# A change to a kernel

A Trainium2 kernel in raw Bass. Each change is traced through the code before it is run; then its result is given, and at the end why.

## The inputs

From the reference program:

~~~python
D_MODEL = 1024
BATCH = 1
SEQ = 512
DEPTH = 1
MEM_LEN = 256
HEAD_DIM = 64
CONV_CH = D_MODEL // 4
ATTN_HEADS = (3 * D_MODEL // 4) // HEAD_DIM
ATTN_WIDTH = ATTN_HEADS * HEAD_DIM
MIX_WIDTH = CONV_CH + ATTN_WIDTH
IN_WIDTH = 2 * CONV_CH + 3 * ATTN_WIDTH
CONV_KERNEL = 31
DILATED_BRANCHES = ((128, 1), (512, 4), (2048, 16))
ROPE_THETA = 10000.0
MEM_HEADS = 4
MEM_HEAD_DIM = D_MODEL // MEM_HEADS
N_GROUPS = 4
EXPERTS_PER_GROUP = 8
N_EXPERTS = N_GROUPS * EXPERTS_PER_GROUP
TOP_K = 2
EXPERT_FF = D_MODEL // 2
DISPATCH_BLOCK = 256
NORM_EPS = 1e-6
LN_EPS = 1e-5
N_HEADS_ATTN = 8
D_ATTN = N_HEADS_ATTN * HEAD_DIM
Q_BLOCK = 128
D_SSM = D_MODEL // 2
SSM_GROUP = 16
N_SSM_GROUPS = D_SSM // SSM_GROUP
SSM_STATE = 64
DT_MIN = 1e-3
DT_MAX = 1e-1
N_EXPERT_GROUPS = 4
N_EXPERTS_2 = N_EXPERT_GROUPS * EXPERTS_PER_GROUP
D_EXPERT = D_MODEL // 4
D_IN_PROJ = 3 * D_ATTN + N_HEADS_ATTN + D_SSM + 2 * D_MODEL
EPS = 1e-6
NEG_INF = -1e30
_drawn_inputs = setup_inputs
def setup_inputs(seed=0):
    out = dict(first_inputs(seed))
    for name, value in second_inputs(seed + 1).items():
        if name != "x":
            out[name + "_2"] = value
    return out
def setup_inputs(seed=0):
    import zlib
    import numpy as np
    out = dict(_drawn_inputs(seed))
    spreads = {}
    factors = {'xattn_norm_g': 4.065,
     'mem_norm_g': 3.891,
     'b_router': 5.224,
     'norm_mix_g_2': 3.472,
     'q_norm_g_2': 8.0,
     'k_norm_g_2': 6.496,
     'ssm_A_re_2': 64.0,
     'ssm_B_re_2': 3.155,
     'ssm_B_im_2': 3.254,
     'b_router_group_2': 28.421,
     'b_router_expert_2': 17.942,
     'b_group': 3.398,
     'norm_ffn_g_2': 5.241}
    for name, (base, spread) in spreads.items():
        noise = np.random.default_rng([zlib.crc32(name.encode()), seed]).standard_normal(out[name].shape)
        drawn = base * np.exp(spread * noise) if base else spread * noise
        out[name] = __import__('jax').numpy.asarray(drawn.astype(out[name].dtype))
    for name, factor in factors.items():
        out[name] = (out[name] * factor).astype(out[name].dtype)
    return out
~~~

## The kernel

This version passes the check below. Parts that the changes do not touch are left out, as marked.

~~~python
import math
from contextlib import ExitStack
import numpy as np
import concourse.bass as bass
from concourse import mybir
P = 128
F32 = mybir.dt.float32
I32 = mybir.dt.int32
ACT = mybir.ActivationFunctionType
ALU = mybir.AluOpType
AX = mybir.AxisListType.X
D = 1024
SEQ = 512
T = SEQ // P
KD = D // P
MEM = 256
MT = MEM // P
CONV = 256
TAPS = 31
HEADS = 12
AW = 768
IN1 = 2816
MEM_HEADS = 4
# ... lines 24 to 32 left out
SS = 16
NU = 4
CH = 64
STEPS = SEQ // CH
PAIR = 512
RING = 4
EXPERT_RING = 6
WORK = 12288
PLACES1 = 9
PLACES2 = 18
EPS = 1e-6
# ... lines 44 to 72 left out
def shared_semaphores():
    shared = {}
    total = {}
    for tag, tiles in (("n1", 4), ("n4", 2), ("nm", 4), ("n5", 0), ("n6", 0), ("n7", 0), ("n9", 0)):
        names = (("sumsq", tiles), ("var", 1), ("rstd", 1), ("xn", tiles), ("turned", KD))
# ... lines 78 to 84 stand in the diff
            names = (("sumsq", 2 * T), ("var", T), ("rstd", T), ("xn", T), ("turned", T))
# ... lines 86 to 106 left out
    shared["x5_norm"] = ("a1_norm", HEADS * T * 2 // 3)
# ... lines 108 to 116 stand in the diff
            base += n
# ... lines 118 to 123 left out
    for what, family, first, n in (("lt", "sp_exp", 3, T), ("lsum", "k_done", 4, T), ("rowtok", "sp_ang", 1, 1),
                                   ("planned", "sp_tab", 1, 1)):
# ... lines 126 to 154 left out
def build(nc, a, out):
    es = ExitStack()
    with es:
# ... lines 158 to 160 left out
        def S(name):
            name = RECYCLED.get(name, name)
            name = SHARED.get(name, (name, 0))[0]
            if name not in sems:
                sems[name] = es.enter_context(nc.semaphore(name))
            return sems[name]
        def since(name):
            return SHARED.get(name, (name, 0))[1]
        ps = es.enter_context(nc.psum_tensor("ps", [P, 8, 512], F32))
        ring = sb("ring", [P, EXPERT_RING, KD * 512])
        spare = ring[:, RING:EXPERT_RING, :].rearrange("p a n -> p (a n)")
        kept = sb("kept", [P, 3 * T * D])
        x = kept[:, 0:T * D].rearrange("p (t n) -> p t n", t=T)
        hT = kept[:, T * D:2 * T * D].rearrange("p (k n) -> p k n", k=KD)
        xn = kept[:, 2 * T * D:3 * T * D].rearrange("p (t n) -> p t n", t=T)
        work = sb("work", [P, WORK])
# ... lines 177 to 179 left out
        junk = sb("junk", [P, D])
        junk2 = spare[:, 0:D]
        st = sb("st", [P, 64])
        halves = sb("halves", [P, 16])
        def col(name, i=0, n=1, p0=0, p1=P):
            return cols[p0:p1, COLS[name][0] + i:COLS[name][0] + i + n]
# ... lines 186 to 200 left out
        stage_n = {"pe": 0, "act": 0, "dve": 0}
        chain_n = {"act": 0, "dve": 0, "pool": 0}
        def end_stage(name, eng):
# ... lines 204 to 209 stand in the diff
            chain_n[name] += 1
            ins.then_inc(S(f"{name}_chain"), 1)
            eng.wait_ge(S(f"{name}_chain"), since(f"{name}_chain") + chain_n[name])
        def accumulate(out_, pairs):
            for i, (l, r) in enumerate(pairs):
                last = nc.tensor.matmul(out_, l, r, start=i == 0, stop=i == len(pairs) - 1)
            return last
# ... lines 217 to 221 left out
        def dense(name, w, c0, c1):
            chunks.append((name, w, c0, c1))
# ... lines 224 to 232 stand in the diff
        for nm in ("g0", "g1", "t0", "h0", "t1", "h1"):
            chunks.append((nm, None, 0, 0))
        dense("glu", a["w_glu_2"][0], 0, 512)
        for nm, c0 in (("q", 0), ("k", 512), ("v", 1024)):
# ... lines 237 to 246 left out
        for i, (nm, w, c0, c1) in enumerate(chunks):
# ... lines 248 to 252 left out
        def weight(nm):
            _, _, slot, kt, w, _ = place[nm]
            return ring[:, slot, 0:kt * w].rearrange("p (k n) -> p k n", k=kt)
        def arrived(pe, nm):
            part, _, slot, _, _, count = place[nm]
            pe.wait_ge(S(f"w_landed{int(part)}_{slot}"), since(f"w_landed{int(part)}_{slot}") + count)
# ... lines 259 to 300 left out
        def norm_act(tag, src, width, tiles, dst, gain, at=0, eps=EPS):
# ... lines 302 to 306 left out
        def transposed_act(tag, dst, gain, n=KD):
# ... lines 308 to 310 left out
        def norm_dve(tag, src, width, tiles, mid, dst, gain, at=0, eps=EPS):
# ... lines 312 to 320 left out
        def transposed_dve(tag, dst, gain, n=KD):
# ... lines 322 to 324 left out
        def norm_pool(tag, tiles, at=0):
            nc.gpsimd.wait_ge(S(tag + "_var"), since(tag + "_var") + 1)
            nc.gpsimd.tensor_tensor(st[:, 16 + at:16 + at + tiles], st[:, 8 + at:8 + at + tiles],
                                    halves[:, 0:tiles], ALU.pow).then_inc(S(tag + "_rstd"), 1)
# ... lines 329 to 345 left out
        k1 = A1.take(6, SEQ)
# ... lines 347 to 362 left out
            def L(i):
                link("dve", dve, i)
# ... lines 365 to 400 left out
                        pe.sem_inc(S("w_used0"), 1)
# ... lines 402 to 412 left out
                pe.sem_inc(S("w_used0"), 1)
# ... lines 414 to 421 left out
        def stage1_act(act):
# ... lines 423 to 447 left out
            for g in range(24):
# ... lines 449 to 454 left out
                elif g < 16:
# ... lines 456 to 461 left out
                    nc.scalar.copy(raw(f), ps[:, g % 6, :]).then_inc(S("raw_ready"), 1)
                    act.wait_ge(S("raw_ready"), f + 1)
                    act.sem_inc(S("g1_out"), 1)
# ... lines 465 to 476 stand in the diff
                                             ACT.Sigmoid).then_inc(S("ln_sig"), 1)
            end_stage("act", act)
        def stage1_dve(dve):
            def L(i):
                link("dve", dve, i)
            L(dve.memset(halves[:, :], -0.5))
            dve.sem_inc(S("halves_set"), 1)
# ... lines 484 to 563 left out
            dve.tensor_scalar(st[:, 32:36], st[:, 24:28], 1.0 / CONV, LN_EPS, ALU.mult, ALU.add).then_inc(S("ln_var"), 1)
            dve.wait_ge(S("ln_rstd"), 1)
# ... lines 566 to 571 stand in the diff
            L(dve.tensor_reduce(st[:, 24:28], jv, AX, ALU.add))
            dve.tensor_scalar(st[:, 32:36], st[:, 24:28], 1.0 / CONV, EPS, ALU.mult, ALU.add).then_inc(S("ln_var"), 1)
# ... lines 574 to 576 left out
        HEAD_SCALE = 0.125
        def ROT(f):
            return f + 1
        def stage1_pool(pool):
# ... lines 581 to 586 left out
            for f in range(12):
                pool.wait_ge(S("rot_c_ready"), f + 1)
                pool.wait_ge(S("swap_used"), f + 1)
                if f == 5:
                    pool.wait_ge(S("zeroed"), 16 * (STEPS - 1))
                dst = q1[:, f, :] if f < 6 else k1[:, f - 6, :]
                nc.gpsimd.tensor_tensor(dst, rot_c(f), rot_s(f), ALU.add).then_inc(S("rotated"), 1)
                pool.wait_ge(S("rotated"), ROT(f))
# ... lines 595 to 600 stand in the diff
        pr1 = lambda i: (junk2 if i % 4 < 2 else work[:, WORK - D:WORK])[:, (i % 2) * 512:(i % 2) * 512 + 512]
        pT1 = lambda hp: (spare[:, 2048:6144] if hp % 2 else kept[:, 2 * T * D:3 * T * D]).rearrange(
            "p (m c q) -> p m c q", m=2, c=4)
# ... lines 604 to 610 stand in the diff
# ... lines 611 to 614 left out
        def attn1_pe(pe):
# ... lines 616 to 621 left out
            def scores(i):
                if i >= 4:
                    pe.wait_ge(S("a1_masked"), since("a1_masked") + i - 2)
                for m in range(2):
                    h, t = head1(i + m)
                    r = slice(64 * m, 64 * m + 64)
                    nc.tensor.matmul(ps[:, (i + m) % 4, :], q1[r, h // 2, t * P:t * P + P], k1[r, h // 2, :],
                                     start=True, stop=True).then_inc(S("a1_scores"), 1)
# ... lines 630 to 642 stand in the diff
                j = i - 4
                if 0 <= j < N1:
# ... lines 645 to 653 left out
# ... lines 654 to 660 stand in the diff
                    pe.wait_ge(S("a1_pT"), since("a1_pT") + 8 * hp + 8)
                    if hp:
                        pe.wait_ge(S("a1_sq"), hp)
                        pe.wait_ge(S("a1_out"), since("a1_out") + hp)
                    for c in range(4):
                        for m in range(2):
                            last = nc.tensor.matmul(ps[64 * m:64 * m + 64, 6, :],
# ... lines 668 to 677 stand in the diff
            for i in range(N1 + 5):
                if i < N1:
# ... lines 680 to 684 left out
                    dve.tensor_tensor_reduce(out=sm(i), in0=ps[:, i % 4, :], in1=mask1[:, m0:m0 + SEQ], scale=-1.0,
                                             scalar=BIG, op0=ALU.add, op1=ALU.min,
                                             accum_out=nmax[:, i:i + 1]).then_inc(S("a1_masked"), 1)
# ... lines 688 to 692 left out
                if j >= 0:
                    hp, t, m = j // 8, j % 8 // 2, j % 2
                    dve.wait_ge(S("a1_turned"), since("a1_turned") + j + 1)
                    if hp >= 2 and j % 8 == 0:
# ... lines 697 to 715 stand in the diff
            dve.tensor_scalar(var1, var1, 1.0 / AW, EPS, ALU.mult, ALU.add).then_inc(S("nm_var"), 1)
            end_stage("dve", dve)
# ... lines 718 to 721 left out
        def attn1_act(act):
            for i in range(N1 + 8):
                if i < N1:
                    act.wait_ge(S("a1_masked"), since("a1_masked") + i + 1)
                    if i >= 4:
                        act.wait_ge(S("a1_turned"), since("a1_turned") + i - 3)
                    nc.scalar.activation(pr1(i), sm(i), ACT.Exp, bias=nmax[:, i:i + 1], scale=-1.0,
                                         accum_out=den[:, i:i + 1]).then_inc(S("a1_probs"), 1)
                j = i - 1
                if 0 <= j < N1 and by_act(j):
# ... lines 732 to 850 stand in the diff
            act.wait_ge(S("sp_ang"), 1)
            nc.scalar.activation(sc[:, 5:7, :], sc[:, 5:7, :], ACT.Sin).then_inc(S("sp_sin"), 1)
            act.wait_ge(S("sp_tab"), 1)
            nc.scalar.activation(tab_cs, tab_cs, ACT.Sin).then_inc(S("tab_sin"), 1)
        def s5_scalars_dve(dve):
            def L(i):
                link("dve", dve, i)
# ... lines 858 to 872 left out
            L(dve.tensor_tensor(v(9), v(7), v(8), ALU.subtract))
            full = [P, SS, CH]
# ... lines 875 to 881 stand in the diff
            for c in split_two_pi():
                L(dve.scalar_tensor_tensor(fl(ts), fl(turn), -c, fl(ts), ALU.mult, ALU.add))
# ... lines 884 to 889 left out
            dve.sem_inc(S("sp_tab"), 1)
# ... lines 891 to 926 left out
        def s5_matrices_pool(pool):
            done = [0]
            def op(ins):
                ins.then_inc(S("pool_chain"), 1)
                done[0] += 1
# ... lines 932 to 957 left out
            for u in range(8):
# ... lines 959 to 975 left out
# ... lines 976 to 994 stand in the diff
# ... lines 995 to 997 left out
                op(tt(G_tmp[:, 1], bi, aim, ALU.mult))
# ... lines 999 to 1011 stand in the diff
                for c in range(2):
                    pool.dma_start(Hq[:, :, c, :], by_quad(Hm)[:, q, :, 288 * c:288 * c + 256]).then_inc(S("hq_in"), 16)
            pool.wait_ge(S("ks_ready"), 8)
# ... lines 1015 to 1022 stand in the diff
# ... lines 1023 to 1041 left out
        def s5_kernel_dve(dve, q):
            dve.wait_ge(S("k_done"), q + 1)
            dve.tensor_copy(KS[:, q, 32:256], ps[:, 7, 32:256]).then_inc(S("ks_ready"), 1)
# ... lines 1045 to 1047 left out
        XSCALE = (D // MEM_HEADS) ** -0.5
        def xattn_pe(pe):
            pe.wait_ge(S("n5_hd"), since("n5_hd") + T)
# ... lines 1051 to 1056 stand in the diff
                    last.then_inc(S("q5_sum"), 1)
                pe.wait_ge(S("q5_sum"), since("q5_sum") + 4 * (c + 1))
                pe.sem_inc(S("w_used0"), 1)
            end_stage("pe", pe)
            for i in range(NX + 2):
                if i < NX:
# ... lines 1063 to 1069 stand in the diff
                    h = j // T
                    pe.wait_ge(S("x5_pT"), since("x5_pT") + j + 1)
# ... lines 1072 to 1078 stand in the diff
                j = i - 1
                if 0 <= j < NX:
# ... lines 1081 to 1084 left out
                        last = nc.tensor.transpose(ps[:, 2 + j % 2, m * P:m * P + P], pr(j)[:, m * P:m * P + P], ident[:, :])
# ... lines 1086 to 1095 stand in the diff
                    s5_turned_act(act, i - 1)
                if i < NX:
# ... lines 1098 to 1100 left out
                    nc.scalar.activation(pr(i)[:, 0:MEM], ps[:, i % 2, 0:MEM], ACT.Exp, bias=nmax[:, i:i + 1], scale=-1.0,
                                         accum_out=den[:, i:i + 1]).then_inc(S("x5_probs"), 1)
                if i >= 2 and (i - 2) % T == T - 1:
                    h = (i - 2) // T
                    for e in range(2):
                        act.wait_ge(S("x5_pv"), since("x5_pv") + 2 * h + e + 1)
                        nc.scalar.copy(hT[:, 2 * h + e, :], ps[:, 4 + e, :]).then_inc(S("x5_out"), 1)
            for b in range(2):
# ... lines 1109 to 1114 stand in the diff
                if j >= 0:
# ... lines 1116 to 1119 left out
                    dve.tensor_copy(pxT(h)[:, :, t * P:t * P + P],
                                    ps[:, 2 + j % 2, 0:MEM].rearrange("p (m q) -> p m q", m=MT)).then_inc(S("x5_pT"), 1)
# ... lines 1122 to 1159 left out
        def resnorm_pe(r, n, src, names, part, m=None):
            def turn(t):
# ... lines 1162 to 1168 stand in the diff
                turn_rows(t).then_inc(S(f"{n}_turned"), 1)
# ... lines 1170 to 1181 left out
            def lsum(t):
# ... lines 1183 to 1185 left out
                else:
# ... lines 1187 to 1196 stand in the diff
                        if m and b and t >= 2 and k == 1:
# ... lines 1198 to 1203 left out
                pe.wait_ge(S(r + "_sum"), since(r + "_sum") + T * (b + 1))
# ... lines 1205 to 1211 stand in the diff
                lsum(3)
# ... lines 1213 to 1281 left out
        def resnorm_pool(n, t0=0, t1=T):
            for t in range(t0, t1):
                nc.gpsimd.wait_ge(S(f"{n}_var"), since(f"{n}_var") + t + 1)
                nc.gpsimd.tensor_tensor(st[:, 16 + t:17 + t], st[:, 12 + t:13 + t], halves[:, 0:1], ALU.pow).then_inc(
                    S(f"{n}_rstd"), 1)
        def resnorm_dve(r, n, gain, m=None):
            dve = nc.vector
            def L(i):
                link("dve", dve, i)
# ... lines 1291 to 1324 left out
            def L(i):
                link("dve", dve, i)
# ... lines 1327 to 1373 left out
            def L(i):
                link("dve", dve, i)
# ... lines 1376 to 1431 left out
            def L(i):
                link("dve", dve, i)
# ... lines 1434 to 1567 left out
        def up_matmuls(dst, xT, view, ff, k0=0, k1=KD):
# ... lines 1569 to 1888 left out
        def over_sp(sp, m, wa, wb, wc, ff):
            sp.wait_ge(S(f"planned{m}"), since(f"planned{m}") + 1)
            pairs = sp.value_load(n_blk[0:1, 0:1], min_val=0, max_val=NOV // 2)
            with sp.Fori(0, NOV // 2) as i:
                with sp.If(i < pairs):
# ... lines 1894 to 1902 left out
                    for p in range(2):
# ... lines 1904 to 1906 left out
# ... lines 1907 to 1913 stand in the diff
            work[:, at:at + int(np.prod(shape))])
        xn_flat = xn[:, :, :].rearrange("p t n -> p (t n)")
# ... lines 1916 to 1965 left out
            def L(i):
                link("dve", dve, i)
# ... lines 1968 to 2104 left out
            def op(ins):
                ins.then_inc(S("s5_rot"), 1)
                n[0] += 1
                return n[0]
# ... lines 2109 to 2153 left out
                        last = nc.tensor.matmul(ps[:, 4 + f, :], weight("glu")[:, k, f * P:f * P + P], gl_a[:, k, :],
                                                start=k == 0, stop=k == NU - 1)
# ... lines 2156 to 2168 left out
            def L(i):
                link("dve", dve, i)
# ... lines 2171 to 2283 left out
            def L(i):
                link("dve", dve, i)
# ... lines 2286 to 2515 left out
        def _(sp):
# ... lines 2517 to 2526 left out
            for b in range(2):
                sp.wait_ge(S(f"g_out{b}"), 16 * SS // 2)
                sp.wait_ge(S(f"h_out{b}"), 16 * SS // 4)
# ... lines 2530 to 2534 left out
        def _(pe):
            pe.wait_ge(S("id_in"), 32)
# ... lines 2537 to 2543 stand in the diff
# ... lines 2544 to 2559 left out
# ... lines 2560 to 2566 stand in the diff
# ... lines 2567 to 2580 left out
# ... lines 2581 to 2587 stand in the diff
# ... lines 2588 to 2694 left out
~~~

## The check

Each version is built for the chip and then run in the instruction-level simulator with its race detector on. The run must end, and the outputs must be finite and agree with the reference within bounds. A version can fail by a data race, a semaphore race, a deadlock, NaN or inf, wrong values, a read of memory that it has not written, or a refusal by the build. The simulator fills memory that was never written with NaN and refuses most reads of bytes that still belong to an earlier tile.

## Change 1, to the kernel above

~~~diff
--- before.py
+++ after.py
@@ -78,7 +78,7 @@
         if tag == "n1":
             names = (("sumsq", T), ("var", T), ("rstd", T), ("xn", T), ("turned", T))
         if tag == "n4":
-            names = (("sumsq", MT), ("var", 1), ("rstd", 1), ("xn", MT), ("turned", 4))
+            names = (("sumsq", MT), ("var", 1), ("rstd", 1), ("xn", MT), ("turned", MT))
         if tag == "nm":
             names = (("sumsq", 1), ("var", 1), ("rstd", 1), ("xn", T), ("turned", 2))
         if not tiles:
@@ -108,9 +108,9 @@
     shared["x5_max"] = ("a1_sq", HEADS // 2)
     for t in range(T):
         shared[f"xback_{t}"] = (f"x_tile_{t}", 16)
-    for family, tags in (("sum", (("g1", 24), ("m4", 12), ("r3", 8), ("q5", 8), ("r5", 8), ("u", 4), ("glu", 4),
+    for family, tags in (("sum", (("g1", 24), ("m4", 16), ("r3", 8), ("q5", 8), ("r5", 8), ("u", 4), ("glu", 4),
                                   ("fox", 12), ("mx", 32), ("r8", 8))),
-                         ("out", (("g1", 24), ("m4", 12), ("fox", 12)))):
+                         ("out", (("g1", 24), ("m4", 22), ("fox", 12)))):
         base = 0
         for tag, n in tags:
             shared[f"{tag}_{family}"] = (f"dense_{family}", base)
@@ -204,6 +204,9 @@
             stage_n[name] += 1
             eng.drain().then_inc(S("stage_done"), 1)
             eng.wait_ge(S("stage_done"), 3 * stage_n[name])
+        def pass_stage(name, eng):
+            stage_n[name] += 1
+            eng.drain().then_inc(S("stage_done"), 1)
         def after_stage(eng, n):
             eng.wait_ge(S("stage_done"), 3 * n)
         def link(name, eng, ins):
@@ -224,9 +227,9 @@
         w_in = a["w_in"][0]
         for c in range(6):
             dense(f"in{c}", w_in, 512 * c, min(512 * c + 512, IN1))
-        for nm in ("w_xk", "w_xv", "w_out", "w_xq", "w_xo"):
-            for c in range(2):
-                dense(f"{nm}{c}", a[nm][0], 512 * c, 512 * c + 512)
+        for nm, c in (("w_xk", 0), ("w_xk", 1), ("w_xv", 0), ("w_out", 0), ("w_out", 1), ("w_xv", 1),
+                      ("w_xq", 0), ("w_xq", 1), ("w_xo", 0), ("w_xo", 1)):
+            dense(f"{nm}{c}", a[nm][0], 512 * c, 512 * c + 512)
         n_first = len(chunks)
         w2i = a["w_in_2"][0]
         dense("u", w2i, 1544, 2056)
@@ -465,12 +468,21 @@
                 else:
                     t, c = (g - 16) % T, (g - 16) // T
                     w = 512 if c == 0 else 256
+                    if g == 18:
+                        act.wait_ge(S("swap_used"), 12)
+                        act.dma_start(memx, a["mem"][0].rearrange("(t p) n -> p t n", p=P)).then_inc(S("mem_in"), 16)
                     nc.scalar.copy(v1[:, t, c * 512:c * 512 + w], ps[:, g % 6, 0:w]).then_inc(S("g1_out"), 1)
                     if g == 17:
                         act.wait_ge(S("conv_turned"), 1)
                         for i in range(2):
                             nc.scalar.copy(ctok[:, 2 * i:2 * i + 2, :],
                                            ps[:, 6 + i, :].rearrange("p (t n) -> p t n", t=2)).then_inc(S("ctok_in"), 1)
+                    if g == 19:
+                        act.wait_ge(S("mem_in"), 16)
+                        for t in range(MT):
+                            nc.scalar.activation(junk[:, :], memx[:, t, :], ACT.Square, accum_out=st[:, t:t + 1]).then_inc(
+                                S("n4_sumsq"), 1)
+                            act.wait_ge(S("n4_sumsq"), since("n4_sumsq") + t + 1)
                     if g == 20:
                         act.wait_ge(S("ln_done"), 1)
                         nc.scalar.activation(junk2[:, 0:1024], ctok[:, :, :].rearrange("p t n -> p (t n)"),
@@ -566,6 +578,11 @@
             L(dve.tensor_tensor(ctok[:, :, :], ctok[:, :, :], bc(st[:, 36:40]), ALU.mult))
             L(dve.tensor_tensor(ctok[:, :, :], ctok[:, :, :], rb("ln_g"), ALU.mult))
             dve.tensor_tensor(ctok[:, :, :], ctok[:, :, :], rb("ln_b"), ALU.add).then_inc(S("ln_done"), 1)
+            dve.wait_ge(S("n4_sumsq"), since("n4_sumsq") + MT)
+            dve.tensor_scalar(st[:, 8:8 + MT], st[:, 0:MT], 1.0 / D, EPS, ALU.mult, ALU.add).then_inc(S("n4_var"), 1)
+            dve.wait_ge(S("n4_rstd"), since("n4_rstd") + 1)
+            for t in range(MT):
+                dve.tensor_scalar(memx[:, t, :], memx[:, t, :], st[:, 16 + t:17 + t], None, ALU.mult).then_inc(S("n4_xn"), 1)
             dve.wait_ge(S("ln_sig"), 1)
             L(dve.tensor_tensor(ctok[:, :, :], ctok[:, :, :], jv, ALU.mult))
             L(dve.tensor_tensor(jv, ctok[:, :, :], ctok[:, :, :], ALU.mult))
@@ -595,6 +612,8 @@
             for i in range(2):
                 pool.wait_ge(S("ln_var"), i + 1)
                 nc.gpsimd.tensor_tensor(st[:, 36:40], st[:, 32:36], halves[:, 0:T], ALU.pow).then_inc(S("ln_rstd"), 1)
+                if i == 0:
+                    norm_pool("n4", MT)
         N1 = HEADS * T
         sm = lambda i: junk[:, (i % 2) * 512:(i % 2) * 512 + 512]
         pr = lambda i: junk2[:, (i % 2) * 512:(i % 2) * 512 + 512]
@@ -604,7 +623,35 @@
         sq1 = lambda hp: spare[:, 7168 + 512 * (hp % 2):7680 + 512 * (hp % 2)]
         var1, rstd1, sd1 = st[:, 56:60], st[:, 60:64], st[:, 24:28]
         memx = work[:, 9216:11264].rearrange("p (m n) -> p m n", m=MT)
-        memT = work[:, 4096:6144].rearrange("p (k n) -> p k n", k=KD)
+        memT = work[:, 9216:11264].rearrange("p (m k n) -> p m k n", m=MT, k=KD)
+        def kv(u):
+            at = (6144, 3072)[u // 2 % 2] + 512 * (u // 4) + 256 * (u % 2)
+            return work[:, at:at + 256]
+        kx = lambda f: kv(f)
+        vx = lambda m, f: kv(8 + 2 * (f // 2) + m)[:, P * (f % 2):P * (f % 2) + P]
+        def kv_products(u, dst, k0, k1):
+            for k in range(k0, k1):
+                if u < 8:
+                    last = nc.tensor.matmul(dst.rearrange("p (m n) -> p m n", m=MT),
+                                            weight(f"w_xk{u // 4}")[:, k, u % 4 * P:u % 4 * P + P], memT[:, :, k, :],
+                                            start=k == 0, stop=k == KD - 1)
+                else:
+                    c4, m = divmod(u - 8, MT)
+                    last = nc.tensor.matmul(dst, memT[:, m, k, :],
+                                            weight(f"w_xv{c4 // 2}")[:, k, c4 % 2 * 256:c4 % 2 * 256 + 256],
+                                            start=k == 0, stop=k == KD - 1)
+            if k1 == KD:
+                last.then_inc(S("m4_sum"), 1)
+        def kv_weights(pe, u):
+            if u:
+                pe.wait_ge(S("m4_sum"), since("m4_sum") + u)
+                pe.sem_inc(S("w_used0"), 1)
+            arrived(pe, ("w_xk0", "w_xk1", "w_xv0", "w_xv1")[u // 4])
+        def keep_kv(act, u, src):
+            act.wait_ge(S("m4_sum"), since("m4_sum") + u + 1)
+            nc.scalar.copy(kv(u), src).then_inc(S("m4_out"), 1)
+        KV_IN_LOOP = 13
+        loop_bank = ps[:, 7, 256:512]
         nmax = sb("nmax", [P, 64])
         den = sb("den", [P, 64])
         rden = sb("rden", [P, 64])
@@ -630,13 +677,19 @@
             def memory_turned():
                 for t in range(MT):
                     pe.wait_ge(S("n4_xn"), since("n4_xn") + t + 1)
-                pe.wait_ge(S("a1_masked"), since("a1_masked") + N1)
-                for k in range(KD):
-                    for t in range(MT):
-                        last = nc.tensor.transpose(ps[:, k // 2, (k % 2) * MEM + t * P:(k % 2) * MEM + t * P + P],
+                    for k in range(KD):
+                        last = nc.tensor.transpose(ps[:, 4 + 2 * t + k // 4, (k % 4) * P:(k % 4) * P + P],
                                                    memx[:, t, k * P:k * P + P], ident[:, :])
-                    if k % 2:
-                        last.then_inc(S("n4_turned"), 1)
+                    last.then_inc(S("n4_turned"), 1)
+            def projection(i):
+                u, q = divmod(i - 2, 4)
+                k0, k1 = (0, 0, 3, 6, KD)[q:q + 2] if u < KV_IN_LOOP - 1 else (0, 0, 4, KD)[q:q + 2]
+                if q == 0:
+                    pe.wait_ge(S("m4_out"), since("m4_out") + 4 + u)
+                if q == 1 and u % 4 == 0:
+                    kv_weights(pe, u)
+                if q:
+                    kv_products(u, loop_bank, k0, k1)
             pe.wait_ge(S("rotated"), ROT(11))
             scores(0)
             for i in range(N1 + 6):
@@ -654,7 +707,7 @@
                     last.then_inc(S("a1_turned"), 1)
                 if i % 2 == 0 and i + 2 < N1:
                     scores(i + 2)
-                if i == N1 + 4:
+                if i == 0:
                     memory_turned()
                 if i >= 13 and (i - 13) % 8 == 0:
                     hp = (i - 13) // 8
@@ -668,10 +721,16 @@
                                                     v1[:, c, (2 * hp + m) * 64:(2 * hp + m) * 64 + 64],
                                                     pT1(hp)[:, m, c, :], start=c == 0, stop=c == 3)
                     last.then_inc(S("a1_pv"), 1)
+                if 2 <= i < 1 + 4 * KV_IN_LOOP:
+                    projection(i)
                 if i >= 18 and (i - 18) % 8 == 0:
                     sums((i - 18) // 8)
+            pe.wait_ge(S("a1_masked"), since("a1_masked") + N1)
+            kv_products(KV_IN_LOOP, ps[:, 3, 0:256], 0, KD)
+            pe.wait_ge(S("m4_out"), since("m4_out") + 4 + KV_IN_LOOP)
             sums(5).then_inc(S("nm_sumsq"), 1)
-            end_stage("pe", pe)
+            pass_stage("pe", pe)
+            pe.wait_ge(S("a1_out"), since("a1_out") + HEADS // 2)
         def attn1_dve(dve):
             def L(i):
                 link("dve", dve, i)
@@ -697,19 +756,13 @@
                         dve.wait_ge(S("a1_pv"), since("a1_pv") + hp - 1)
                     dve.tensor_copy(pT1(hp)[:, m, :, t * P:t * P + P],
                                     ps[:, 4 + j % 2, :].rearrange("p (c q) -> p c q", c=4)).then_inc(S("a1_pT"), 1)
-                if i == 24:
-                    dve.wait_ge(S("n4_sumsq"), since("n4_sumsq") + MT)
-                    dve.tensor_scalar(st[:, 8:8 + MT], st[:, 0:MT], 1.0 / D, EPS, ALU.mult, ALU.add).then_inc(
-                        S("n4_var"), 1)
-                if i in (32, 36):
-                    t = (i - 32) // 4
-                    dve.wait_ge(S("n4_rstd"), since("n4_rstd") + 1)
-                    dve.tensor_scalar(memx[:, t, :], memx[:, t, :], st[:, 16 + t:17 + t], None, ALU.mult).then_inc(
-                        S("n4_xn"), 1)
-            for b in (1, 3):
-                dve.wait_ge(S("n4_turned"), since("n4_turned") + b + 1)
-                dve.tensor_tensor(memT[:, 2 * b:2 * b + 2, :], ps[:, b, :].rearrange("p (k n) -> p k n", k=2),
-                                  col("mem_g", 2 * b, 2).unsqueeze(2).to_broadcast([P, 2, MEM]), ALU.mult)
+                if i == 3:
+                    for b in (5, 6, 7):
+                        t, k = (b - 4) // 2, b % 2 * 4
+                        dve.wait_ge(S("n4_turned"), since("n4_turned") + t + 1)
+                        dve.tensor_tensor(memT[:, t, k:k + 4, :], ps[:, b, :].rearrange("p (k n) -> p k n", k=4),
+                                          col("mem_g", k, 4).unsqueeze(2).to_broadcast([P, 4, P]), ALU.mult).then_inc(
+                            S("m4_out"), 1)
             dve.wait_ge(S("nm_sumsq"), since("nm_sumsq") + 1)
             L(dve.tensor_reduce(var1.unsqueeze(2), ps[:, 7, 0:8 * T].rearrange("p (t n) -> p t n", t=T)[:, :, 0:HEADS // 2], AX,
                                 ALU.add))
@@ -732,119 +785,79 @@
                     act.wait_ge(S("a1_rden"), since("a1_rden") + j + 1)
                     nc.scalar.activation(pr1(j), pr1(j), ACT.Identity, scale=rden[:, j:j + 1]).then_inc(
                         S("a1_norm_act"), 1)
-                if i in (10, 11):
-                    t = i - 10
-                    if t == 0:
-                        act.wait_ge(S("mem_in"), 16)
-                    nc.scalar.activation(hT[:, 2 * t:2 * t + 2, :].rearrange("p a n -> p (a n)"), memx[:, t, :], ACT.Square,
-                                         accum_out=st[:, t:t + 1]).then_inc(S("n4_sumsq"), 1)
-                if i == 12:
-                    act.wait_ge(S("n4_sumsq"), since("n4_sumsq") + MT)
+                if i == 1:
+                    act.wait_ge(S("n4_turned"), since("n4_turned") + 1)
+                    for k in range(4):
+                        last = nc.scalar.activation(memT[:, 0, k, :], ps[:, 4, k * P:k * P + P], ACT.Identity,
+                                                    scale=col("mem_g", k))
+                    last.then_inc(S("m4_out"), 1)
+                if i >= 5 and i % 4 == 1 and (i - 5) // 4 < KV_IN_LOOP - 1:
+                    keep_kv(act, (i - 5) // 4, loop_bank)
+                if i == N1 + 6:
+                    keep_kv(act, KV_IN_LOOP - 1, loop_bank)
                 if i >= 15 and (i - 15) % 8 == 0:
                     hp = (i - 15) // 8
                     act.wait_ge(S("a1_pv"), since("a1_pv") + hp + 1)
                     nc.scalar.activation(sq1(hp), ps[:, 6, :], ACT.Square).then_inc(S("a1_sq"), 1)
                     nc.scalar.activation(hT[:, 2 + hp, :], ps[:, 6, :], ACT.Identity, scale=col("attn_out_g", hp)).then_inc(
                         S("a1_out"), 1)
-                if i == N1 + 6:
-                    for b in (0, 2):
-                        act.wait_ge(S("n4_turned"), since("n4_turned") + b + 1)
-                        for k in (2 * b, 2 * b + 1):
-                            nc.scalar.activation(memT[:, k, :], ps[:, b, (k % 2) * MEM:(k % 2) * MEM + MEM], ACT.Identity,
-                                                 scale=col("mem_g", k))
+            keep_kv(act, KV_IN_LOOP, ps[:, 3, 0:256])
+            nc.scalar.activation(sc[:, 0, :], col("log_dt", 0, SS), ACT.Exp).then_inc(S("sp_exp"), 1)
             end_stage("act", act)
         def attn1_pool(pool):
             for j in range(N1):
                 if not by_act(j):
                     pool.wait_ge(S("a1_rden"), since("a1_rden") + j + 1)
                     nc.gpsimd.tensor_scalar(pr1(j), pr1(j), rden[:, j:j + 1], None, ALU.mult).then_inc(S("a1_norm"), 1)
-                if j == 26:
-                    norm_pool("n4", MT)
             pool.wait_ge(S("nm_var"), since("nm_var") + 1)
             nc.gpsimd.tensor_tensor(rstd1, var1, halves[:, 0:T], ALU.pow).then_inc(S("nm_rstd"), 1)
         def conv_mix_pe(pe):
             for t in range(T):
                 pe.wait_ge(S("nm_xn"), since("nm_xn") + t + 1)
             for k in range(2):
-                pe.wait_ge(S("m4_out"), since("m4_out") + 5 + k)
                 for t in range(T):
                     last = nc.tensor.transpose(ps[:, 4 + k, t * P:t * P + P], ctok[:, t, k * P:k * P + P], ident[:, :])
                 last.then_inc(S("nm_turned"), 1)
         def conv_mix_act(act):
             for k in range(2):
                 act.wait_ge(S("nm_turned"), since("nm_turned") + k + 1)
-                nc.scalar.activation(hT[:, k, :], ps[:, 4 + k, :], ACT.Identity, scale=col("conv_out_g", k))
-        kx = work[:, 6144:8192].rearrange("p (k n) -> p k n", k=KD)
-        vx = work[:, 8192:10240].rearrange("p (m n) -> p m n", m=MT)
+                nc.scalar.activation(hT[:, k, :], ps[:, 4 + k, :], ACT.Identity, scale=col("conv_out_g", k)).then_inc(
+                    S("m4_out"), 1)
         A5 = Area(kx_end := 5 * 2048)
         pxT = lambda h: (work[:, 0:1024] if h % 2 else big1[:, 0:1024]).rearrange("p (m q) -> p m q", m=MT)
-        qx = work[:, 0:4096].rearrange("p (k n) -> p k n", k=KD)
-        def mem_pe(pe):
-            for c in range(2):
-                arrived(pe, f"w_xk{c}")
-                for i in range(4):
-                    f = 4 * c + i
-                    last = accumulate(ps[:, f, 0:MEM], [(weight(f"w_xk{c}")[:, k, i * P:i * P + P], memT[:, k, :])
-                                                        for k in range(KD)])
-                    last.then_inc(S("m4_sum"), 1)
-                pe.wait_ge(S("m4_sum"), since("m4_sum") + 4 * (c + 1))
-                pe.sem_inc(S("w_used0"), 1)
-            conv_mix_pe(pe)
-            for c in range(2):
-                arrived(pe, f"w_xv{c}")
-                for t in range(MT):
-                    g = 8 + 2 * c + t
-                    pe.wait_ge(S("m4_out"), since("m4_out") + g - 7)
-                    last = accumulate(ps[:, g - 8, :], [(memT[:, k, t * P:t * P + P], weight(f"w_xv{c}")[:, k, :])
-                                                        for k in range(KD)])
-                    last.then_inc(S("m4_sum"), 1)
-                pe.wait_ge(S("m4_sum"), since("m4_sum") + 8 + 2 * (c + 1))
-                pe.sem_inc(S("w_used0"), 1)
-            end_stage("pe", pe)
+        qx = lambda f: work[:, 512 * f:512 * f + 512] if f < 2 else work[:, 8192 + 512 * f:8704 + 512 * f]
         def mem_act(act):
+            conv_mix_act(act)
             s5_scalars_act(act)
-            for g in range(12):
-                act.wait_ge(S("m4_sum"), since("m4_sum") + g + 1)
-                if g < 8:
-                    nc.scalar.copy(kx[:, g, :], ps[:, g, 0:MEM]).then_inc(S("m4_out"), 1)
-                    if g == 7:
-                        conv_mix_act(act)
-                else:
-                    c, t = (g - 8) // 2, g % 2
-                    nc.scalar.copy(vx[:, t, c * 512:c * 512 + 512], ps[:, g - 8, :]).then_inc(S("m4_out"), 1)
-            end_stage("act", act)
         zeros = work[:, WORK - D:WORK]
-        def mem_dve(dve):
-            s5_scalars_dve(dve)
-            end_stage("dve", dve)
         Gm = nc.dram_tensor("ssm_g", [P, SS * PAIR], F32).ap()
         Hm = nc.dram_tensor("ssm_h", [P, SS, 2 * 288], F32).ap()
         Tm = nc.dram_tensor("ssm_t", [4, P, 4, 2, 256], F32).ap()
         Km = nc.dram_tensor("ssm_tabs", [P, 3 * SS * CH], F32).ap()
-        small = work[:, 10240:12288]
-        raw_bc = small[:, 0:1024]
+        small = work[:, 8192:9216]
+        raw_bc = work[:, 5120:6144]
         B_bar = raw_bc[:, 0:512].rearrange("p (c i n) -> p c i n", c=2, n=16)
         C_raw = raw_bc[:, 512:1024].rearrange("p (c i n) -> p c i n", c=2, n=16)
-        sc = small[:, 1024:1344].rearrange("p (a b) -> p a b", b=SS)
-        pw = small[:, 1344:1632].rearrange("p (c e b) -> p c e b", c=2, b=SS)
-        nim = small[:, 1632:1776].rearrange("p (e b) -> p e b", b=SS)
-        prv = small[:, 1776:2032].rearrange("p (c e b) -> p c e b", c=2, b=SS)
+        sc = small[:, 0:320].rearrange("p (a b) -> p a b", b=SS)
+        pw = small[:, 320:608].rearrange("p (c e b) -> p c e b", c=2, b=SS)
+        nim = small[:, 608:752].rearrange("p (e b) -> p e b", b=SS)
+        prv = small[:, 752:1008].rearrange("p (c e b) -> p c e b", c=2, b=SS)
         tab_cs = work[:, 0:2 * SS * CH].rearrange("p (a s n) -> p a s n", a=2, n=CH)
         tab_r = junk2[:, :].rearrange("p (s n) -> p s n", n=CH)
         by_quad = lambda v: v.rearrange("p (f q) n -> p q f n", q=4)
         B_mask = spare[:, 7168:8192].rearrange("p (c i h n) -> p c i h n", c=2, i=SS, h=2)
         H_buf = spare[:, 3072:5376].rearrange("p (a f c e h n) -> p a f c e h n", a=2, f=2, c=2, e=9, h=2)
         H_tmp = spare[:, 5376:6528].rearrange("p (a f e n) -> p a f e n", a=4, f=2, e=9)
-        G_tmp = work[:, 4096:5120].rearrange("p (a f e n) -> p a f e n", a=4, f=2, e=8)
+        G_tmp = work[:, 2048:3072].rearrange("p (a f e n) -> p a f e n", a=4, f=2, e=8)
+        G_tmp_late = work[:, 1024:2048].rearrange("p (a f e n) -> p a f e n", a=4, f=2, e=8)
         B_tmp = spare[:, 5376:6400].rearrange("p (a i n) -> p a i n", a=4, n=16)
-        Hq = work[:, 4096:6144].rearrange("p (f c n) -> p f c n", f=4, c=2)
-        KS = work[:, 10240:11264].rearrange("p (q n) -> p q n", q=4)
+        Hq = work[:, 1024:3072].rearrange("p (f c n) -> p f c n", f=4, c=2)
+        KS = work[:, 5120:6144].rearrange("p (q n) -> p q n", q=4)
         def G_of(n):
             return spare[:, 3072 + PAIR * n:3072 + PAIR * (n + 1)] if n < 8 else xn_flat[:, PAIR * (n - 8):PAIR * (n - 7)]
         def pair_of(n):
             return n // 4 + 4 * (n % 4)
         def s5_scalars_act(act):
-            nc.scalar.activation(sc[:, 0, :], col("log_dt", 0, SS), ACT.Exp).then_inc(S("sp_exp"), 1)
             act.wait_ge(S("sp_ra"), 1)
             nc.scalar.activation(sc[:, 3, :], sc[:, 1, :], ACT.Exp).then_inc(S("sp_exp"), 1)
             nc.scalar.activation(sc[:, 15, :], sc[:, 1, :], ACT.Exp, scale=float(STEPS)).then_inc(S("sp_exp"), 1)
@@ -875,7 +888,7 @@
             chunk = row("iota_chunk").unsqueeze(1).to_broadcast(full)
             fl = lambda w: w.rearrange("p a b -> p (a b)")
             tc, ts = tab_cs[:, 0], tab_cs[:, 1]
-            turn = junk[:, :].rearrange("p (s n) -> p s n", n=CH)
+            turn = work[:, 2048:3072].rearrange("p (s n) -> p s n", n=CH)
             L(dve.tensor_tensor(ts, v(8).unsqueeze(2).to_broadcast(full), chunk, ALU.mult))
             L(dve.tensor_scalar(fl(turn), fl(ts), 1.0 / TWO_PI, ROUND, ALU.mult, ALU.add))
             L(dve.tensor_scalar(fl(turn), fl(turn), -ROUND, None, ALU.add))
@@ -976,19 +989,15 @@
                 pool.dma_start(by_quad(Hm)[:, Q, f0:f0 + 2, :],
                                spare[:, 3072 + 1152 * (u % 2):4224 + 1152 * (u % 2)].rearrange("p (f n) -> p f n", f=2)
                                ).then_inc(S(f"h_out{u % 2}"), 16)
-            resnorm_pool("n5", 0, 1)
+                if 1 <= u < T:
+                    resnorm_pool("n5", u - 1, u)
+                if u == T - 1:
+                    resnorm_pool("n5", T - 1, T)
             for b in range(2):
                 pool.wait_ge(S(f"h_out{b}"), 16 * 4)
-            pool.wait_ge(S("m4_sum"), since("m4_sum") + 12)
-            for u in range(8):
+            for u in range(4):
                 Q, f0 = u // 2, 2 * (u % 2)
-                if 1 <= u < T:
-                    resnorm_pool("n5", u, u + 1)
-                if u < 4:
-                    op(nc.gpsimd.memset(spare[:, 3072 + 1024 * u:4096 + 1024 * u], 0.0))
-                if u == 4:
-                    pool.wait_ge(S("n5_turned"), since("n5_turned") + T)
-                    op(nc.gpsimd.memset(xn_flat, 0.0))
+                op(nc.gpsimd.memset(spare[:, 3072 + 1024 * u:4096 + 1024 * u], 0.0))
                 sh = [P, 2, 8, 16]
                 br, bi = (by_quad(B_bar[:, c])[:, Q, f0:f0 + 2, :].unsqueeze(2).to_broadcast(sh) for c in range(2))
                 are, aim = (prv[:, c].rearrange("p e (f q) -> p q f e", q=4)[:, Q, f0:f0 + 2, :].unsqueeze(3).to_broadcast(sh)
@@ -999,13 +1008,14 @@
                 op(tt(G_tmp[:, 2], br, aim, ALU.mult))
                 op(tt(G_tmp[:, 3], bi, are, ALU.mult))
                 settle()
-                area = (spare[:, 3072:7168] if u < 4 else xn_flat)[:, 1024 * (u % 4):1024 * (u % 4) + 1024].rearrange(
-                    "p (f c e h n) -> p f c e h n", f=2, c=2, e=8, h=2)
+                area = spare[:, 3072 + 1024 * u:4096 + 1024 * u].rearrange("p (f c e h n) -> p f c e h n", f=2, c=2, e=8, h=2)
                 for h, r in enumerate(halves):
                     op(tt(area[r, :, 0, :, h, :], G_tmp[r, 0], G_tmp[r, 1], ALU.subtract))
                     op(tt(area[r, :, 1, :, h, :], G_tmp[r, 2], G_tmp[r, 3], ALU.add))
                 settle()
                 pool.sem_inc(S("g_ready"), 1)
+            pool.wait_ge(S("g_late"), 4)
+            pool.wait_ge(S("tab_out"), 32)
             for q in range(4):
                 if q:
                     pool.wait_ge(S("k_done"), q)
@@ -1015,8 +1025,34 @@
             pool.wait_ge(S("zeroed"), 16 * (STEPS - 1))
             for s in range(STEPS):
                 pool.dma_start(Tm[s // 2, :, :, s % 2, 32 * s:256], KS[:, :, 0:256 - 32 * s]).then_inc(S("t_out"), 16)
+        def s5_late_dve(dve):
+            def L(i):
+                link("dve", dve, i)
+            tt = dve.tensor_tensor
+            dve.wait_ge(S("tab_out"), 32)
+            dve.wait_ge(S("pool_chain"), since("pool_chain") + 8)
+            dve.wait_ge(S("n5_turned"), since("n5_turned") + T)
+            L(dve.memset(xn_flat, 0.0))
+            for u in range(4, 8):
+                Q, f0 = u // 2, 2 * (u % 2)
+                sh = [P, 2, 8, 16]
+                br, bi = (by_quad(B_bar[:, c])[:, Q, f0:f0 + 2, :].unsqueeze(2).to_broadcast(sh) for c in range(2))
+                are, aim = (prv[:, c].rearrange("p e (f q) -> p q f e", q=4)[:, Q, f0:f0 + 2, :].unsqueeze(3).to_broadcast(sh)
+                            for c in range(2))
+                L(tt(G_tmp_late[:, 0], br, are, ALU.mult))
+                L(tt(G_tmp_late[:, 1], bi, aim, ALU.mult))
+                L(tt(G_tmp_late[:, 2], br, aim, ALU.mult))
+                L(tt(G_tmp_late[:, 3], bi, are, ALU.mult))
+                area = xn_flat[:, 1024 * (u - 4):1024 * (u - 3)].rearrange("p (f c e h n) -> p f c e h n", f=2, c=2, e=8, h=2)
+                for h, r in enumerate((slice(0, 64), slice(64, P))):
+                    L(tt(area[r, :, 0, :, h, :], G_tmp_late[r, 0], G_tmp_late[r, 1], ALU.subtract))
+                    L(tt(area[r, :, 1, :, h, :], G_tmp_late[r, 2], G_tmp_late[r, 3], ALU.add))
+                dve.sem_inc(S("g_late"), 1)
         def s5_turn_pe(pe, n):
-            pe.wait_ge(S("g_ready"), n // 2 + 1)
+            if n < 8:
+                pe.wait_ge(S("g_ready"), n // 2 + 1)
+            else:
+                pe.wait_ge(S("g_late"), n // 2 - 3)
             if n:
                 pe.wait_ge(S("gt_out"), n)
             for b in range(4):
@@ -1051,6 +1087,8 @@
             pe.wait_ge(S("n5_ha"), since("n5_ha") + T)
             for c in range(2):
                 arrived(pe, f"w_xq{c}")
+                if c == 1:
+                    pe.wait_ge(S("m4_out"), since("m4_out") + 22)
                 for i in range(4):
                     last = accumulate(ps[:, 4 * c + i, :], [(weight(f"w_xq{c}")[:, k, i * P:i * P + P], hT[:, k, :])
                                                             for k in range(KD)])
@@ -1063,7 +1101,7 @@
                     h, t = i // T, i % T
                     if i >= 2:
                         pe.wait_ge(S("x5_probs"), since("x5_probs") + i - 1)
-                    accumulate(ps[:, i % 2, 0:MEM], [(qx[:, 2 * h + e, t * P:t * P + P], kx[:, 2 * h + e, :])
+                    accumulate(ps[:, i % 2, 0:MEM], [(qx(2 * h + e)[:, t * P:t * P + P], kx(2 * h + e))
                                                      for e in range(2)]).then_inc(S("x5_scores"), 1)
                 j = i - 2
                 if j >= 0 and j % T == T - 1:
@@ -1072,7 +1110,7 @@
                     for e in range(2):
                         if h >= 1:
                             pe.wait_ge(S("x5_out"), since("x5_out") + 2 * h - 1 + e)
-                        accumulate(ps[:, 4 + e, :], [(vx[:, m, (2 * h + e) * P:(2 * h + e + 1) * P], pxT(h)[:, m, :])
+                        accumulate(ps[:, 4 + e, :], [(vx(m, 2 * h + e), pxT(h)[:, m, :])
                                                      for m in range(MT)]).then_inc(S("x5_pv"), 1)
                 if i < NX:
                     s5_turn_pe(pe, i)
@@ -1086,10 +1124,12 @@
                     last.then_inc(S("x5_turned"), 1)
             end_stage("pe", pe)
         def xattn_act(act):
+            for u in (KV_IN_LOOP + 1, KV_IN_LOOP + 2):
+                keep_kv(act, u, ps[:, 4 + u % 2, 0:256])
             act.wait_ge(S("tab_out"), 32)
             for f in range(KD):
                 act.wait_ge(S("q5_sum"), since("q5_sum") + f + 1)
-                nc.scalar.mul(qx[:, f, :], ps[:, f, :], -XSCALE)
+                nc.scalar.mul(qx(f), ps[:, f, :], -XSCALE)
             end_stage("act", act)
             for i in range(NX + 2):
                 if 1 <= i <= NX:
@@ -1109,6 +1149,7 @@
                 act.wait_ge(S(f"g_out{b}"), 16 * SS // 2)
             end_stage("act", act)
         def xattn_dve(dve):
+            s5_late_dve(dve)
             end_stage("dve", dve)
             for i in range(NX + 2):
                 j = i - 2
@@ -1162,7 +1203,7 @@
                 if t >= 2:
                     pe.wait_ge(S(f"{n}_hd"), since(f"{n}_hd") + t - 1)
                     pe.wait_ge(S(f"{n}_ha"), since(f"{n}_ha") + t - 1)
-                if t == 3:
+                if t == 3 and r != "r3":
                     keep_busy(2, 2)
                 pe.wait_ge(S(f"{n}_xn"), since(f"{n}_xn") + t + 1)
                 pe.wait_ge(S(f"{n}_xa"), since(f"{n}_xa") + t + 1)
@@ -1187,10 +1228,28 @@
                     pe.wait_ge(S(f"onehot{m}"), since(f"onehot{m}") + t - 1)
                 nc.tensor.matmul(logit_tile(t), LT[:, t % 2, :], col("sum36", 0, NG + NE), start=True,
                                  stop=True).then_inc(S(f"lsum{m}"), 1)
+            def attention_first(nm):
+                for ks in (range(2, KD), range(2)):
+                    for t in range(T):
+                        if ks[0] and t == 2:
+                            conv_mix_pe(pe)
+                        if ks[0] and t == 3:
+                            pe.wait_ge(S("m4_out"), since("m4_out") + 5 + KV_IN_LOOP)
+                        if ks[0] == 0 and t == 0:
+                            pe.wait_ge(S("m4_out"), since("m4_out") + 7 + KV_IN_LOOP)
+                        for k in ks:
+                            last = nc.tensor.matmul(ps[:, t, :], src(k)[:, t * P:t * P + P], weight(nm)[:, k, :],
+                                                    start=k == 2, stop=k == 1)
+                        if ks[0] == 0:
+                            last.then_inc(S("r3_sum"), 1)
             pe = nc.tensor
             for b, nm in enumerate(names):
                 arrived(pe, nm)
+                if r == "r3" and b == 0:
+                    attention_first(nm)
                 for t in range(T):
+                    if r == "r3" and b == 0:
+                        break
                     for k in range(KD):
                         last = nc.tensor.matmul(ps[:, b * T + t, :], src(k)[:, t * P:t * P + P], weight(nm)[:, k, :],
                                                 start=k == 0, stop=k == KD - 1)
@@ -1205,7 +1264,14 @@
                 pe.sem_inc(S(f"w_used{part}"), 1)
             if m:
                 logits(2)
+            if r == "r3":
+                pe.wait_ge(S("n5_added"), since("n5_added") + T + 2)
+                for u in (KV_IN_LOOP + 1, KV_IN_LOOP + 2):
+                    kv_products(u, ps[:, 4 + u % 2, 0:256], 0, KD)
             turn(3)
+            if r == "r3":
+                pe.wait_ge(S("m4_sum"), since("m4_sum") + 16)
+                pe.sem_inc(S("w_used0"), 1)
             if m:
                 lsum(2)
                 logits(3)
@@ -1907,7 +1973,7 @@
                         sp.dma_start(unit_target(ff, "d", at),
                                      wc[0, bass.ds(es[p], 1)].rearrange("o (h i c) n -> i (o h) (c n)", h=2, c=ff // 2 // P)
                                      ).then_inc(S(f"over{m}_down_{p}"), 16)
-        STAGES_TO_MOE1 = 1 + 1 + 1 + 2
+        STAGES_TO_MOE1 = 1 + 1 + 2
         sp_ = lambda at, *shape: (lambda v: v if len(shape) == 1 else v.rearrange("p (a b) -> p a b", a=shape[0]))(
             spare[:, at:at + int(np.prod(shape))])
         wk_ = lambda at, *shape: (lambda v: v if len(shape) == 1 else v.rearrange("p (a b) -> p a b", a=shape[0]))(
@@ -2537,7 +2603,6 @@
             stage1_pe(pe)
             pe.wait_ge(S("par_in"), 16 * 5)
             attn1_pe(pe)
-            mem_pe(pe)
             resnorm_pe("r3", "n5", lambda k: hT[:, k, :], ["w_out0", "w_out1"], 0)
             xattn_pe(pe)
             resnorm_pe("r5", "n6", lambda k: hT[:, k, :], ["w_xo0", "w_xo1"], 0, 6)
@@ -2560,7 +2625,6 @@
         @block.scalar
         def _(act):
             stage1_act(act)
-            act.dma_start(memx, a["mem"][0].rearrange("(t p) n -> p t n", p=P)).then_inc(S("mem_in"), 16)
             attn1_act(act)
             mem_act(act)
             resnorm_act("r3", "n5", "xattn_g")
@@ -2581,7 +2645,7 @@
         def _(dve):
             stage1_dve(dve)
             attn1_dve(dve)
-            mem_dve(dve)
+            s5_scalars_dve(dve)
             resnorm_dve("r3", "n5", "xattn_g")
             xattn_dve(dve)
             resnorm_dve("r5", "n6", "moe_g", 6)
~~~

### Trace

1. Hunks in order.
 - Semaphore tables: n4_turned goes 4→2 (MT). m4_sum takes 16 places of dense_sum, m4_out 22 of dense_out.
 - New `pass_stage`; the weight chunk order becomes xk0, xk1, xv0, out0, out1, xv1.
 - stage1_act: memx DMA at g==18, squares into `junk` and st[:,0:2] at g==19. stage1_dve and stage1_pool normalise memx.
 - memT moves to work 9216:11264, over memx; kv units sit at 6144 and 3072; helpers are added.
 - attn1: 13 projections run inside the loop in bank 7 columns 256:512; unit 13 goes to bank 3. The PE end stage becomes `pass_stage`.
 - mem_pe/mem_dve dissolve. small, raw_bc, G_tmp, Hq, KS, qx and turn move.
 - Late G work goes to DVE with `g_late`. resnorm r3 uses `attention_first` and units 14, 15.
 - STAGES_TO_MOE1 goes 5→4.

2. m4_sum: units 0..15 each increment once, 16 in all. m4_out: memT 4 (1 on ACT, 3 on DVE); units 0..13 make 18; conv_mix_act 2 make 20; units 14, 15 make 22. `since+5+KV_IN_LOOP` = 18 and 7+13 = 20 match unit 13 kept and conv k=1 kept. The totals agree with 16 and 22.

3. Can the four memT increments come from two engines and be mistaken? `projection(2)` waits for 4+0, which needs all four, and unit 0's copy cannot happen before its products. For i=6, u=1 waits for 5: unit 0 kept. Only ACT increments later. Closed.

4. memT overlies memx. memT[:,t] spans the same 1024 words as memx[:,t]. `memory_turned` transposes memx t=0 into banks 4, 5 and t=1 into banks 6, 7. n4_turned fires after each t, so ACT writing memT[:,0,0:4] waits for +1, when all eight t=0 transposes have completed. DVE's b=5 has t=0 (wait 1), k=4; b=6 has t=1, k=0; b=7 has k=4. Every source read precedes its overwrite.

5. Banks 4 and 5 in the loop. PE at i=0 issues `memory_turned`. The ordinary turns of j=i-4 use ps[:,4+j%2], first at i=4. What waits for memT evacuation? `projection(2)` at q=0 waits m4_out ≥ 4 at i=2, before i=4. Bank 6's first pv is at i=13. Bank 7 columns 256:512 are first written by a projection at i=3, also after that wait. Bank collision at bank 5: one reader only. Are banks 4..7 free at i=0? Stage 1's g%6 uses 0..5 and conv uses 6, 7; stage1_act and stage1_dve finish their copies before the attention. memory_turned waits n4_xn, which DVE increments after ln_done. That follows ctok_in, so banks 6, 7 were read by then. Banks 4, 5 held g=22, 23 (22%6=4, 23%6=5), read by ACT. PE must wait on those copies; the `end_stage` of stage 1 on ACT closes with all three engines at 3*n, if PE ends a stage as well (lines left out). The passing code's own score writes of banks 0..3 need the same.

6. Deadlock at i=0..3. PE i=0: scores(0), then scores(2), memory_turned. ACT i=1: exp of i=1 first, which needs a1_masked 2; then n4_turned. DVE i=3: the tensor_tensor_reduce of scores 3 comes first, issued by PE at i=0. PE's scores(4) at i=2 precede projection(2) and wait a1_masked ≥ 2, met. ACT at i≥4 waits a1_turned ≥ i-3, which comes at PE i=4, after projection(2) is satisfied by DVE at i=3. DVE at i=3 has j<0 if j=i-5, or waits turned only from PE i=4 onward. No cycle.

7. In-loop units. u=0 runs at i=2..5: q=1 k 0:3, q=2 3:6, q=3 6:8 with the increment at i=5. ACT keeps at i=5, the slot (5-5)//4=0. PE i=6 waits m4_out 5: ACT i=5 first needs a1_masked 6, whose scores come at PE i=2. Good. u=12 runs at i=50..52: q=1 0:4, q=2 4:8. The limit is i<1+52=53, so q=2 at 52 is included. ACT's condition (i-5)//4<12 excludes u=12, kept at i=N1+6=54, within range(56). u=11: PE i=49; ACT i=49. Is PE range(54) enough? Yes.

8. Does bank 7 collide with `sums`? Sums write 0:8*T columns of bank 7, from PE, while ACT copies columns 256:512 of bank 7. sums(0) comes at i=18: 18-2=16, q=0, where projection(18) first waits m4_out 8, i.e. unit 3 kept. Later i=26, 34, 42, 50 give (i-2)%4=0 likewise. sums(5) follows the wait for m4_out 4+13=17, with unit 12 kept. Projection is issued before sums at the same i, so no ACT read overlaps.

9. has_written in bank 7: a start clears the whole bank's bits, but bytes stay. Do sums open a group across several matmuls while a projection is open? Projection groups are open at q=1..3 only, and sums at q=0 lie between them. A sums group closes in its own call; columns are per hp (`0:HEADS//2` reduced later). Data persist. The scores' banks are separate, and memory transposes come earlier.

10. Weights: kv_weights(u) for u=4, 8, 12 waits m4_sum ≥u and frees a slot. Order xk0, xk1, xv0, then out0, out1, xv1. xv1 is still held by units 12..15 when w_out0 and w_out1 are consumed and released; w_used0 is a counter released in use order: after xk0, xk1, xv0 come out0, out1, then xv1 released at the end after m4_sum 16. That is chunk order. RING is 4: xv1 is sixth; it needs two releases, xk0 and xk1. Since u=12 arrives after three releases, it can load.

11. kv regions. kv(u): u//2%2 picks 6144 or 3072, plus 512*(u//4)+256*(u%2). u=0,1→6144, 6400; u=2→3072; u=4→6656; u=14→3072+1536+256*0=4608, u=15→4864. They span 6144:8192 and 3072:5120. vx(m,f)=kv(8+2*(f//2)+m): column block c4 and m match the products. Is 3072:8192 of work free while q1,k1 are read? q1 and k1 are 12×512 = 6144 words in an Area whose base is left out. k1's head 0 is still needed only early if units are written progressively: u=0,1 written at i=5, 9; u=2 at i=13. With k1 at 3072:6144, k1 f=0 (3072:3584) is used by heads 0, 1, i=0..7. u=2,3 write 3072:3584 at i=13, 17; u=6,7 write 3584:4096 at i=29, 33, with pair 1 done by i=15; u=10, 11 write 4096:4608 at i=45, 49, with pair 2 done. This placement matches that layout of k1. The v1 area might be 6144:9216 (its base is left out); v1 is read by pv until i=53, with v1[:,c,...] 4×768 = 3072 words.

12. Does kv at 6144 then overwrite v1? If v1 were at 6144, u=0 at i=5 would destroy it before pv at i=13. The old memT at 4096:6144 was written only after N1, and the old kx at 6144:8192 after the attention, so the old layout permits this reading. The placement of v1 lies in left-out lines. pr1 uses work 11264:12288 and memx 9216:11264; what 6144:9216 holds in stage 1 is left out too. `act.wait_ge(S("swap_used"), 12)` before memx's DMA shows that swap buffers occupied 9216+. The printed lines do not decide where v1 sits.

13. junk at g==19: sm also uses junk, but later. `turn` leaves junk for work 2048:3072: written by DVE after the attention.

14. s5: `sp_exp` is now written by attn1_act into sc[:,0], work 8192+. end_stage on ACT follows. v1 would have pv done: its a1_pv was waited. small, 8192:9216, is clear of kv (to 8192). raw_bc 5120:6144 is k1's f=4,5 under this layout; raw_bc's loader lies in left-out lines.

15. Stages: PE pass_stage drains without waiting, then waits a1_out 6. DVE and ACT still end_stage, three increments. Could a PE drain count for a later stage before others? PE's next end_stage is in xattn_pe; before it PE waits q5_sum and the n5 families, which need ACT and DVE past that stage. Closed.

16. resnorm r3: banks 4, 5 of `conv_mix_pe` in the t loop, then b=1 uses 4+t, after m4_out 20. Units 14, 15 write ps[:,4],[:,5] 0:256 after n5_added T+2, so w_out1's t=0,1 sums have been read. turn(3) goes to an unseen bank; xattn waits m4_out 22 before banks 4..7. ACT keeps 14, 15 in xattn_act, after resnorm_act; turn(3)'s xn inputs are independent of that. memT at 9216 must survive: qx f≥2 starts at 9216, written only after both keeps on ACT. Good.

17. Late G: G_tmp_late 1024:2048 waits tab_out; pool's Hq 1024:3072 waits g_late 4 and tab_out. g_late increments follow linked ops. xn_flat memset waits n5_turned. s5_late_dve waits pool_chain+8 while pool does not yet need DVE except for work issued earlier. pxT for odd h, at work 0:1024, overlies qx(0) and qx(1); those serve h=0 only, and scores for h=0 finish before h=1's tiles.

18. Forecast: the handshakes traced close. The riskiest access is keep_kv's early write at 6144 inside the loop, with v1's place unprinted; the wait on m4_sum and the progressive k1 addressing suggest it was laid out for that. The remaining doubt is a race in the unseen areas; a pass is the more likely outcome.

Verdict before the run: it passes the check (chance of passing: 66 in 100).

### Result

The version deadlocked.

~~~text
DeadlockException: Deadlock detected!
simulate(): machine quiescent with 13 timeline(s) still parked — deadlock:
  Core 0: PE waits for an instruction of its own.
  The program has branches, so an instruction said to be still to come may never run.
  Core 0: PE is stuck at I-1682 (EventSemaphore, just before kernel.py:1254): dense_sum (Sem159) is 42 and must be >= 44. PE I-1691 (Matmult, kernel.py:1254) would add 1, but comes 8 instructions after this wait, on the same engine; 81 more instructions would add to it.
  Core 0: PL is stuck at I-11892 (TensorTensor, kernel.py:1351): norm_var (Sem247) is 6 and must be >= 7. DVE I-9740 (TensorScalarPtr, kernel.py:1382) would add 1, but comes 5 instructions after I-9731, w
~~~

## Trying a fix

PE waits in `pe.wait_ge(S(r + "_sum"), since(r + "_sum") + T * (b + 1))` for `dense_sum` >= 44. The table gives g1 24 places and m4 16, so r3 starts at 40. But PE issues units 14 and 15 after both r3 blocks. At b=0 the count is 24 + 14 + 4 = 42, and PE's next increments stand behind this wait. The line with `("m4", 16)` set it off. Pool's wait for `norm_var` 7 (6 now) is `n5_var`, whose DVE producer likely waits for an r3 sum; the message is cut there. The table must follow issue order: fourteen m4 sums, eight r3 sums, then two late ones. The late waits in `keep_kv` and before xv1's release of `w_used0` carry the same slip and need 47 and 48.

~~~diff
--- before.py
+++ after.py
@@ -109,5 +109,5 @@
     for t in range(T):
         shared[f"xback_{t}"] = (f"x_tile_{t}", 16)
-    for family, tags in (("sum", (("g1", 24), ("m4", 16), ("r3", 8), ("q5", 8), ("r5", 8), ("u", 4), ("glu", 4),
+    for family, tags in (("sum", (("g1", 24), ("m4", 14), ("r3", 10), ("q5", 8), ("r5", 8), ("u", 4), ("glu", 4),
                                   ("fox", 12), ("mx", 32), ("r8", 8))),
                          ("out", (("g1", 24), ("m4", 22), ("fox", 12)))):
@@ -649,5 +649,6 @@
             arrived(pe, ("w_xk0", "w_xk1", "w_xv0", "w_xv1")[u // 4])
         def keep_kv(act, u, src):
-            act.wait_ge(S("m4_sum"), since("m4_sum") + u + 1)
+            count = since("m4_sum") + u + 1 if u <= KV_IN_LOOP else since("r3_sum") + 2 * T + u - KV_IN_LOOP
+            act.wait_ge(S("m4_sum"), count)
             nc.scalar.copy(kv(u), src).then_inc(S("m4_out"), 1)
         KV_IN_LOOP = 13
@@ -1271,5 +1272,5 @@
             turn(3)
             if r == "r3":
-                pe.wait_ge(S("m4_sum"), since("m4_sum") + 16)
+                pe.wait_ge(S("m4_sum"), since("r3_sum") + 2 * T + 2)
                 pe.sem_inc(S("w_used0"), 1)
             if m:
~~~

r3 now starts at 38, so its two block waits ask for 42 and 46, which PE has then reached. Units 14 and 15 bring 47 and 48, and q5 still starts at 48. All these increments come from PE in issue order, and `dense_out` already follows its order. The remaining risk is a fault beyond the old deadlock, in the moved S5 areas or the late DVE work, or a left-out wait with a fixed count. A pass is likelier than not. Chance of passing: 77 in 100.

The patched version passed the check.

The run confirms that the new bases end the deadlock and that no further fault shows in the simulator; the patched version was not run on a chip. The patch cures the fault and adds no wait, so units 14 and 15 keep their late place. r3's ten places now include two sums that are not r3's. No run tested the changed waits apart from the table. What Pool's wait depended on was a guess at left-out lines.

## Why change 1 failed

`since()` is a fixed offset, set by the loop that assigns `shared[f"{tag}_{family}"] = (f"dense_{family}", base)` in table order. A wait through it counts rightly when each earlier tag makes as many increments as the table gives it places, all increments of the earlier tags come before those of its own tag that it waits for, and no increment of a later tag comes before these. Before the change this held for these lines: `mem_pe` issued all twelve of m4's products before `resnorm_pe` began r3. A chip would hang too: the code makes PE wait in its own stream for a count only its later instructions supply.

The trace in hindsight. Step 2 is true but stopped short: "0..15 each increment once, 16 in all ... The totals agree with 16 and 22." It checked the number of increments and not the time at which they happen. Step 16 had the contradicting fact in hand: units 14 and 15 are issued "after n5_added T+2", after the r3 sums. Step 15 looked only at the stage counts. Step 18's "the handshakes traced close" is false, because no step took up `dense_sum` across tags.

Step 16's check of `keep_kv` for units 14 and 15 also missed that its waits, 39 and 40, could have been met by r3's sums instead of the products. The patched version removes that too, by counting these units from r3's base.

To carry over. When a change moves work past another phase, and the two share a semaphore with fixed offsets by table order, run the count at each wait in the order in which the increments can happen, which is issue order when PE's matmuls make them all, as here, and do not check only the total per tag.
